# A change to a kernel

A Trainium2 kernel in Tile for eight cores. Each change is traced through the code before it is run; then its result is given, and at the end why.

## The inputs

From the reference program:

~~~python
D_MODEL = 2048
BATCH = 1
SEQ = 512
DEPTH = 1
CHUNK = 64
Q_BLOCK = 128
SB_HEADS = 8
SB_HEAD_DIM = 128
D_SB = SB_HEADS * SB_HEAD_DIM
D_CONV = D_MODEL // 2
CONV_WIDTH = 31
D_FF = 4 * D_MODEL
EPS = 1e-6
IN_SPLITS = (D_SB, D_SB, D_SB, D_CONV, D_CONV, D_MODEL, D_MODEL)
D_IN = sum(IN_SPLITS)
kernel_name = "stickbreak_conformer_gated_hybrid"
_drawn_inputs = setup_float32
def setup_float32(seed: int = 0) -> dict:
    key = jax.random.key(0)
    ks = jax.random.split(key, 17)
    L = DEPTH
    nrm = lambda k, shape, fan_in: jax.random.normal(k, shape, jnp.float32) * (fan_in ** -0.5)
    gain = lambda k, shape: 1.0 + 0.02 * jax.random.normal(k, shape, jnp.float32)
    small = lambda k, shape: 0.02 * jax.random.normal(k, shape, jnp.float32)
    return {
        "x": jax.random.normal(ks[0], (BATCH, SEQ, D_MODEL), jnp.float32),
        "g_pre_mix": gain(ks[1], (L, D_MODEL)),
        "w_in": nrm(ks[2], (L, D_MODEL, D_IN), D_MODEL),
        "b_in": small(ks[3], (L, D_IN)),
        "w_dw": nrm(ks[4], (L, CONV_WIDTH, D_CONV), CONV_WIDTH),
        "b_dw": small(ks[5], (L, D_CONV)),
        "g_conv_ln": gain(ks[6], (L, D_CONV)),
        "b_conv_ln": small(ks[7], (L, D_CONV)),
        "w_sb_out": nrm(ks[8], (L, D_SB, D_MODEL), D_SB),
        "w_conv_out": nrm(ks[9], (L, D_CONV, D_MODEL), D_CONV),
        "w_o": nrm(ks[10], (L, D_MODEL, D_MODEL), D_MODEL),
        "g_post_mix": gain(ks[11], (L, D_MODEL)),
        "g_pre_mlp": gain(ks[12], (L, D_MODEL)),
        "w_up": nrm(ks[13], (L, D_MODEL, D_FF), D_MODEL),
        "w_down": nrm(ks[14], (L, D_FF, D_MODEL), D_FF),
        "g_post_mlp": gain(ks[15], (L, D_MODEL)),
    }
def setup_float32(seed=0):
    import zlib
    import numpy as np
    out = dict(_drawn_inputs(seed))
    spreads = {}
    factors = {'g_pre_mix': 2.985,
     'g_conv_ln': 15.006,
     'b_conv_ln': 15.854,
     'g_post_mix': 10.698,
     'g_pre_mlp': 42.163,
     'g_post_mlp': 55.548,
     'b_in': 4.075,
     'b_dw': 5.563}
    for name, (base, spread) in spreads.items():
        noise = np.random.default_rng([zlib.crc32(name.encode()), seed]).standard_normal(out[name].shape)
        drawn = base * np.exp(spread * noise) if base else spread * noise
        out[name] = __import__('jax').numpy.asarray(drawn.astype(out[name].dtype))
    for name, factor in factors.items():
        out[name] = (out[name] * factor).astype(out[name].dtype)
    return out
def setup_inputs():
    return {k: jnp.asarray(v).astype(jnp.bfloat16) for k, v in setup_float32(0).items()}
~~~

## The kernel

This version passes the check below. Parts that the changes do not touch are left out, as marked.

~~~python
from concourse import mybir
import concourse.bass as bass
from concourse.masks import make_identity, make_lower_triangular
AX = ("core_a", "core_b", "hbm")
def input_shard_spec():
    col = (None, None, AX)
    return {
        "x": (None, AX, None),
        "w_sb_out": col, "w_conv_out": col, "w_o": col, "w_up": col,
        "w_down": (None, AX, None), "w_dw": col,
        "b_dw": (None, AX), "g_conv_ln": (None, AX), "b_conv_ln": (None, AX),
    }
def kernel(tc, ins, outs):
    E = mybir.EngineType
    with tc.manual_schedule(engines={E.PE, E.DVE, E.Activation, E.Pool, E.SP}):
        body(tc, ins, outs[0])
def body(tc, ins, out):
    nc = tc.nc
    bf = mybir.dt.bfloat16
    f32 = mybir.dt.float32
    AF = mybir.ActivationFunctionType
    ALU = mybir.AluOpType
    AXX = mybir.AxisListType.X
    G = [list(range(8))]
    EPS = 1e-6
    ISQ = 1.0 / (128 ** 0.5)
    x, w_in, b_in = ins["x"], ins["w_in"], ins["b_in"]
    V, S, P, T, SP = nc.vector, nc.scalar, nc.gpsimd, nc.tensor, nc.sync
    with tc.sbuf_pool(name="sb", bufs=1) as sb, tc.sbuf_pool(name="tmp", bufs=3) as tmp, \
            tc.psum_pool(name="mm", bufs=6) as mm:
        cmA = tc.sbuf_pool(name="pA", bufs=1)
        pA = cmA.__enter__()
        def bank(name):
            return mm.tile([128, 512], f32, name=name, tag="mm")
        def bank2(name):
            return mm.tile([128, 512], f32, name=name, tag="m2", bufs=2)
        def tbank(name):
            return mm.tile([128, 1024], bf, name=name, tag="mm")
        def ev(name):
            return tmp.tile([128, 512], f32, name=name, tag="evac")
        def jb(name, n=512):
            return tmp.tile([128, n], bf, name=name, tag="jb", padded_shape=[128, 512]) if n != 512 else tmp.tile([128, 512], bf, name=name, tag="jb")
        xs = pA.tile([128, 8, 128], bf, name="xs")
        vg = pA.tile([16, 128], bf, name="vg")
        vrow = pA.tile([50, 128], bf, name="vrow")
        vdyn = pA.tile([13, 128], bf, name="vdyn")
        xh = x[0].rearrange("t (j h c) -> h t j c", h=2, c=256)
        xs4 = xs[:].rearrange("p (j i) c -> p j (i c)", i=2)
        def load_x(eng, h, j0, j1):
            eng.dma_start(out=xs4[64 * h:64 * h + 64, j0:j1], in_=xh[h, :, j0:j1])
# ... lines 51 to 56 left out
        ident = sb.tile([128, 128], bf, name="ident")
        make_identity(nc, ident[:])
        wba = sb.tile([128, 2, 16, 128], bf, name="wba", tag="W0")
        wkq = sb.tile([128, 2, 16, 128], bf, name="wkq", tag="W1")
        wv = pA.tile([128, 16, 128], bf, name="wv")
        wg = [sb.tile([128, 16, 256], bf, name=f"wg{i}", tag=f"W{2 + i}") for i in range(2)]
        def load_w(dst, base, width, j0, j1):
            SP.dma_start(out=dst[:, 2 * j0:2 * j1], in_=w_in[0, 256 * j0:256 * j1, bass.ds(pid * width + base, width)].rearrange("(k p) c -> p k c", p=128))
        def load_ba(j0, j1):
            load_w(wba[:, 0], 4096, 128, j0, j1)
            load_w(wba[:, 1], 3072, 128, j0, j1)
        def hold(ap):
            P.memset(ap, 0.0)
        wsc = sb.tile([128, 2, 8, 256], bf, name="wsc", tag="WSC")
        wo = sb.tile([128, 16, 256], bf, name="wo", tag="WO")
        load_ba(0, 2)
        S.dma_start(out=vrow[0:16], in_=ins["g_pre_mlp"][0].rearrange("(r c) -> r c", c=128))
        S.dma_start(out=vrow[19:50], in_=ins["w_dw"][0])
        S.dma_start(out=vrow[18:19], in_=ins["b_dw"][:])
        S.dma_start(out=vrow[16:17], in_=ins["g_conv_ln"][:])
        S.dma_start(out=vrow[17:18], in_=ins["b_conv_ln"][:])
# ... lines 78 to 101 left out
        def loads4():
            for g in range(2, 4):
                load_up(sb, g, True)
            for i, s_ in enumerate(("g_post_mlp", "g_post_mix")):
                SP.dma_start(out=g8[:, i], in_=ins[s_][0].rearrange("(b f) -> b f", b=8))
        wup = {}
        def load_up(pool, g, tag=None):
            w_ = pool.tile([128, 2, 1024], bf, name=f"wup{g}", tag=tag if isinstance(tag, str) else f"wup{g}")
            if tag:
                hold(w_[0:1, 0, 0:2])
            SP.dma_start(out=w_[:], in_=ins["w_up"][0, 256 * g:256 * g + 256].rearrange("(k p) c -> p k c", p=128))
            wup[g] = w_
        gpm = sb.tile([128, 256], bf, name="gpm")
        gpo = sb.tile([128, 256], bf, name="gpo")
        g8 = sb.tile([8, 2, 256], bf, name="g8")
        onesf = sb.tile([128, 128], f32, name="onesf")
        V.memset(onesf[:], 1.0)
        mh = sb.tile([128, 4], f32, name="mh")
        V.memset(mh[:], -0.5)
        onesb = sb.tile([128, 1], bf, name="onesb")
        V.memset(onesb[:], 1.0)
        inv2048 = sb.tile([8, 128], f32, name="inv2048")
        V.memset(inv2048[:], 1.0 / 2048)
        e4 = sb.tile([128, 1], f32, name="e4")
        V.memset(e4[:], 4 * EPS)
        negones = pA.tile([128, 128], bf, name="negones")
        V.memset(negones[:], -1.0)
        msk = pA.tile([128, 128], bf, name="msk")
        V.memset(msk[:], 1.0)
        eps1 = sb.tile([128, 1], f32, name="eps1")
        V.memset(eps1[:], EPS)
        up = pA.tile([128, 542], bf, name="up")
        V.memset(up[:, 0:30], 0.0)
        xT = sb.tile([128, 4, 8, 4, 64], bf, name="xT")
        xg0 = sb.tile([128, 2, 8, 2, 64], bf, name="xg0", tag="XG0")
        xg = [None] + [sb.tile([128, 8, 4, 64], bf, name=f"xg{i}", tag=f"XG{i}") for i in range(1, 4)]
        R = sb.tile([128, 512], f32, name="R")
        stc = pA.tile([128, 8, 8], f32, name="stc")
        og = [sb.tile([128, 8, 256], bf, name=f"og{i}", tag=f"X{i}") for i in range(2)]
        ug = [sb.tile([128, 8, 256], bf, name=f"ug{i}", tag=f"X{i + 2}") for i in range(2)]
        cm1 = tc.collective(replica_groups=G, shared_outs=[xT[:], xg0[:], R[:], stc[:], *[t[:] for t in xg[1:] + og + ug]], sems=12)
        cc = cm1.__enter__()
        def XG(k):
            return xg0[:, k // 2, :, k % 2] if k < 4 else xg[k // 4][:, :, k % 4]
        sel64 = pA.tile([128, 64], f32, name="sel64")
        V.tensor_tensor(sel64[:], ident[:, 0:64], ident[:, 64:128], ALU.add)
        vgt = sb.tile([128, 16], f32, name="vgt")
        vt = sb.tile([128, 50], f32, name="vt")
        vh = sb.tile([128, 50], f32, name="vh")
        vd = sb.tile([128, 13], f32, name="vd")
        vdh = sb.tile([128, 13], f32, name="vdh")
        ss = sb.tile([128, 4], f32, name="ss")
        xgo = pA.tile([128, 16, 64], bf, name="xgo")
        xTo = pA.tile([128, 16, 64], bf, name="xTo")
        xTg = pA.tile([128, 16, 64], bf, name="xTg")
        Ro = pA.tile([128, 64], f32, name="Ro")
        pb = bank("pb")
        pa = bank("pa")
        warm = bank("warm")
        def warmup(n):
            for _ in range(n):
                T.matmul(warm[:, 0:128], ident[:], ident[:], start=True, stop=True)
        def mm512(p_, w_, k, **kw):
            T.matmul(p_[:].rearrange("p (r s) -> p r s", r=8), w_, XG(k), **kw)
        def ba(k0, k1):
            for w, p_ in ((0, pb), (1, pa)):
                for k in range(k0, k1):
                    mm512(p_, wba[:, w, k], k, start=(k == 0), stop=(k == 15))
        tp4 = []
        def expand_x(j, h=None):
            src_ = tp4[0][:, j]
            dst = xgo[:, 4 * j:4 * j + 4].rearrange("p (h i) s -> p h i s", h=2)
            g_ = vgt[:, 4 * j:4 * j + 4].rearrange("p (h i) -> p h i", h=2)
            if h is None:
                V.tensor_tensor(dst, src_, g_.unsqueeze(3).to_broadcast([128, 2, 2, 64]), ALU.mult)
            else:
                V.tensor_tensor(dst[:, h], src_[:, h], g_[:, h].unsqueeze(2).to_broadcast([128, 2, 64]), ALU.mult)
        def send_xg(i):
            k0, k1 = ((0, 2), (2, 4), (4, 8), (8, 12), (12, 16))[i]
            dst = xg0[:, i] if i < 2 else xg[i - 1][:]
            dst = dst.rearrange("p r k s -> p r (k s)")
            incs = cc.remote_dma_broadcast_einops(dst, xgo[:, k0:k1].rearrange("p k s -> p (k s)"), remote_sem=cc.sems[i], repeat="R p f -> S p R f")
            xinc.append((cc.sems[i], incs, dst))
        def wait_xg(i):
            s_, n_, d_ = xinc[i]
            cc.wait_inc(s_, n_, acquire=[d_])
        def sumsq(i, j0, j1):
            junk = pA.tile([128, 768], bf, name="junk", tag="junk")
            xi = xs[:, j0:j1].rearrange("p j c -> p (j c)")
            V.scalar_tensor_tensor(junk[:, 0:128 * (j1 - j0)], xi, 1.0, xi, ALU.mult, ALU.mult, accum_out=ss[:, i:i + 1])
        def gmm(p_, i, ct, k0, k1):
            for k in range(k0, k1):
                mm512(p_, wg[i][:, k, 128 * ct:128 * ct + 128], k, start=(k == 0), stop=(k == 15))
# ... lines 195 to 213 left out
        D64 = pA.tile([128, 64], f32, name="D64")
# ... lines 215 to 218 left out
        selb = sb.tile([128, 1032], bf, name="selb")
        V.memset(selb[:], 0.0)
        sel16 = sb.tile([128, 16], f32, name="sel16")
        V.tensor_reduce(sel16[:], ident[:].rearrange("p (b a) -> p a b", b=8), axis=AXX, op=ALU.add)
        V.tensor_copy(selb[:].rearrange("p (b c) -> p b c", c=129)[:, :, 0:128].rearrange("p b (a e) -> p b a e", e=8)[:, :, :, 0], sel16[:].unsqueeze(1).to_broadcast([128, 8, 16]))
        sel8 = sb.tile([128, 16], f32, name="sel8")
        V.tensor_reduce(sel8[:], ident[:].rearrange("p (a b) -> p a b", b=8), axis=AXX, op=ALU.add)
        sel2 = sb.tile([128, 128], f32, name="sel2")
        V.tensor_copy(sel2[:].rearrange("p (a b) -> p a b", b=8), sel8[:].unsqueeze(2).to_broadcast([128, 16, 8]))
        rep8 = sb.tile([8, 16, 8], bf, name="rep8")
        V.tensor_copy(rep8[:], ident[0:8, 0:8].unsqueeze(1).to_broadcast([8, 16, 8]))
        perm = sb.tile([128, 16, 8], bf, name="perm")
        V.tensor_copy(perm[:], ident[:].rearrange("p (b a) -> p a b", b=8))
        wait_xg(0)
        ba(0, 2)
        wait_xg(1)
        ba(2, 4)
        pss = bank("pss")
        T.matmul(pss[:, 0:64], onesf[:], D64[:], start=True, stop=True)
        S.activation(Ro[:], pss[:, 0:64], AF.Ln, scale=1.0 / 2048, bias=eps1[:])
        S.activation(Ro[:], Ro[:], AF.Exp, scale=-0.5)
        inc_R = cc.remote_dma_broadcast_einops(R[:].rearrange("p (r s) -> p r s", r=8), Ro[:], remote_sem=cc.sems[5], repeat="R p f -> S p R f")
        loads2()
        S.activation(xTo[:].rearrange("p k s -> p (k s)"), tp[:], AF.Copy)
        S.preload_act_table_set("exp_and_others")
        g00, g01 = bank2("g00"), bank2("g01")
        gmm(g00, 0, 0, 0, 4)
        gmm(g01, 0, 1, 0, 4)
        wait_xg(2)
        ba(4, 8)
        gmm(g00, 0, 0, 4, 8)
        gmm(g01, 0, 1, 4, 8)
        wait_xg(3)
        ba(8, 12)
        vtp = tbank("vtp")
        T.transpose(vtp[:, 0:50], vrow[:], ident[0:50, 0:50])
        V.tensor_copy(vt[:], vtp[:, 0:50])
        V.tensor_scalar(vh[:], vt[:], 0.5, None, ALU.mult)
        for j in range(4):
            V.tensor_tensor(xTg[:, 4 * j:4 * j + 4].rearrange("p (h i) s -> p h i s", h=2), xTo[:, 4 * j:4 * j + 4].rearrange("p (i h) s -> p h i s", i=2),
                            vt[:, 4 * j:4 * j + 4].rearrange("p (h i) -> p h i", h=2).unsqueeze(3).to_broadcast([128, 2, 2, 64]), ALU.mult)
        P.affine_select(out=msk[:], in_=msk[:], compare_op=ALU.is_gt, fill=0.0, base=0, pattern=[[1, 128]], channel_multiplier=-1)
        negL = pA.tile([128, 128], bf, name="negL")
        make_lower_triangular(nc, negL[:], val=-1.0)
        negm = pA.tile([128, 128], bf, name="negm")
        make_lower_triangular(nc, negm[:], val=-1e30)
        xTinc = 0
        for c_ in range(4):
            xTinc += cc.remote_dma_broadcast_einops(xT[:, c_].rearrange("p r k s -> p r (k s)"), xTg[:, 4 * c_:4 * c_ + 4].rearrange("p k s -> p (k s)"), remote_sem=cc.sems[11], repeat="R p f -> S p R f")
        wait_xg(4)
        ba(12, 16)
        vdp = tbank("vdp")
        T.transpose(vdp[:, 0:13], vdyn[:], ident[0:13, 0:13])
        V.tensor_copy(vd[:], vdp[:, 0:13])
        V.tensor_scalar(vdh[:], vd[:], 0.5, None, ALU.mult)
        e16 = pA.tile([16, 8], bf, name="e16")
        V.tensor_tensor(e16[:], ident[0:16, 0:8], ident[0:16, 8:16], ALU.add)
        Esel = pA.tile([16, 8, 128], bf, name="Esel")
        V.tensor_copy(Esel[:], e16[:].unsqueeze(2).to_broadcast([16, 8, 128]))
        def kq(w, p_, ks):
            for k in ks:
                mm512(p_, wkq[:, w, k], k, start=(k == 0), stop=(k == 15))
        pk = bank("pk")
        kq(1, pk, range(16))
        cc.wait_inc(cc.sems[5], inc_R, acquire=[R[:]])
        tb = ev("tb")
        V.tensor_tensor(tb[:], pb[:], R[:], ALU.mult)
# ... lines 286 to 288 left out
        V.tensor_tensor(ta[:], pa[:], R[:], ALU.mult)
        ab = ev("ab")
        S.activation(ab[:], ta[:], AF.Identity, bias=vd[:, 3:4])
        V.scalar_tensor_tensor(up[:, 30:542], tht[:], 1.0, ab[:], ALU.add, ALU.mult)
        cs = [pA.tile([128, 512], f32, name=f"c{i}", tag=f"c{i}") for i in range(3)]
        c = pA.tile([128, 512], bf, name="c")
        P0 = 18
        def gate_tt(pg):
            tg = pA.tile([128, 512], f32, name="tg", tag="tg", bufs=2)
            V.tensor_tensor(tg[:], pg[:], R[:], ALU.mult)
            return tg
        def taps(s0, s1):
            for s in range(s0, s1):
                a_ = cs[2 * (s % 2)]
                if s == 1:
                    V.tensor_scalar(a_[:], up[:, s:s + 512], vh[:, 19 + s:20 + s], None, ALU.mult)
                else:
                    V.scalar_tensor_tensor(a_[:], up[:, s:s + 512], vh[:, 19 + s:20 + s], a_[:], ALU.mult, ALU.add)
        def ptap(s, first=False):
            if first:
                S.activation(cs[1][:], up[:, s:s + 512], AF.Copy, scale=vh[:, 19 + s:20 + s])
            else:
                pt = pA.tile([128, 512], f32, name="pt", tag="pt", bufs=3)
                S.activation(pt[:], up[:, s:s + 512], AF.Copy, scale=vh[:, 19 + s:20 + s])
                P.tensor_tensor(cs[1][:], cs[1][:], pt[:], ALU.add)
        ptap(P0, True)
        for s in range(P0 + 1, P0 + 4):
            ptap(s)
        V.tensor_scalar(cs[0][:], up[:, 30:542], vh[:, 49:50], vt[:, 18:19], ALU.mult, ALU.add)
        taps(0, 5)
        tk = ev("tk")
        V.tensor_tensor(tk[:], pk[:], R[:], ALU.mult)
        kT = pA.tile([128, 512], bf, name="kT")
        qT = pA.tile([128, 512], bf, name="qT")
        S.activation(kT[:], tk[:], AF.Identity, bias=vd[:, 1:2])
        bq = pA.tile([128, 1], f32, name="bq")
        V.tensor_scalar(bq[:], vd[:, 0:1], ISQ, None, ALU.mult)
        taps(5, 7)
        pq = bank("pq")
        kq(0, pq, range(16))
        gmm(g00, 0, 0, 8, 16)
        tq = ev("tq")
        V.tensor_tensor(tq[:], pq[:], R[:], ALU.mult)
        for s in range(P0 + 4, P0 + 6):
            ptap(s)
        S.activation(qT[:], tq[:], AF.Identity, scale=ISQ, bias=bq[:])
        for s in range(P0 + 6, P0 + 9):
            ptap(s)
        taps(7, 12)
        tg00 = gate_tt(g00)
        z = [None] * 4
        sps = [None] * 4
        for j in (3, 2, 1, 0):
            z[j] = bank(f"z{j}")
            n = 512 - 128 * j
            T.matmul(z[j][:, 0:n], kT[:, 128 * j:128 * j + 128], qT[:, 128 * j:512], start=True, stop=True)
        for j in (3, 2, 1, 0):
            n = 512 - 128 * j
            sps[j] = pA.tile([128, n], f32, name=f"sp{j}")
            S.activation(sps[j][:], z[j][:, 0:n], AF.Softplus)
        pv = bank("pv")
        for k in range(16):
            mm512(pv, wv[:, k], k, start=(k == 0), stop=(k == 15))
        gmm(g01, 0, 1, 8, 16)
        for j in (3, 2, 1, 0):
            V.tensor_tensor(sps[j][:, 0:128], sps[j][:, 0:128], msk[:], ALU.mult)
        his, los = [None] * 4, [None] * 4
        for j in (3, 2, 1, 0):
            his[j] = pA.tile([128, 512 - 128 * j], bf, name=f"hi{j}")
            S.activation(his[j][:], sps[j][:], AF.Copy)
        taps(12, 13)
        for j in (3, 2, 1, 0):
            los[j] = pA.tile([128, 512 - 128 * j], bf, name=f"lo{j}")
# ... lines 362 to 365 left out
        vT = pA.tile([128, 512], bf, name="vT")
        for s in range(P0 + 9, 30):
            ptap(s)
        S.activation(vT[:], tv[:], AF.Identity, bias=vd[:, 2:3])
        taps(13, P0)
        V.tensor_tensor(cs[0][:], cs[0][:], cs[2][:], ALU.add)
        V.tensor_tensor(c[:], cs[0][:], cs[1][:], ALU.add)
        def perm_(ap):
            return ap.rearrange("p (t r a) -> p r t a", t=4, r=8)
        def nat_(ap):
            return ap.rearrange("p (r t a) -> p r t a", t=4, r=8)
        th = [sb.tile([128, 2, 512], bf, name=f"th{i}") for i in range(2)]
        def gate(i, ct, mids={}):
            pg = bank2("pg")
            k0 = 0
            for k in sorted(mids):
                gmm(pg, i, ct, k0, k)
                mids[k]()
                k0 = k
            gmm(pg, i, ct, k0, 16)
            return pg
        def gate_act(i, ct, tg):
            S.activation(perm_(th[i][:, ct]), nat_(tg[:]), AF.Tanh, scale=0.5, bias=vdh[:, 5 + 2 * i + ct:6 + 2 * i + ct])
        if True:
            at = []
            for j in (3, 2, 1, 0):
                n = 512 - 128 * j
                T.matmul(z[j][:, 0:n], negL[:], hi[j][:], start=False, stop=False, skip_group_check=True)
                T.matmul(z[j][:, 0:n], negL[:], lo[j][:], start=False, stop=False, skip_group_check=True)
                for j2 in range(j + 1, 4):
# ... lines 396 to 401 left out
            vv = pA.tile([128, 4, 128], bf, name="vv")
            for t in range(4):
                T.transpose(pvv[:, 128 * t:128 * t + 128], vT[:, 128 * t:128 * t + 128], ident[:])
            for j in (3, 2, 1, 0):
                aj = pA.tile([128, 512 - 128 * j], bf, name=f"at{j}")
                S.activation(aj[:], z[j][:, 0:512 - 128 * j], AF.Exp)
                at.insert(0, aj)
            S.activation(vv[:].rearrange("p a b -> p (a b)"), pvv[:, 0:512], AF.Copy)
            gate_act(0, 0, tg00)
            pp = []
            def mid10():
                po = bank("po")
                for j in range(4):
                    T.matmul(po[:, 128 * j:512], vv[:, j], at[j][:], start=(j == 0), stop=(j == 3), skip_group_check=True)
                pp.append(po)
            def stat_mm():
                pst, pdg = bank("pst"), bank("pdg")
                for t in range(4):
                    ct_ = c[:, 128 * t:128 * t + 128]
                    T.matmul(pdg[:, 128 * t:128 * t + 128], ct_, ct_, start=True, stop=True)
                    T.matmul(pst[:, t:t + 1], ct_, onesb[:], start=True, stop=True)
                pp.extend((pst, pdg))
            g10 = gate(1, 0, {9: stat_mm, 11: mid10})
            pst, pdg, po = pp
            sts = pA.tile([128, 8], f32, name="sts")
            for t in range(4):
                jd = pA.tile([128, 128], f32, name="jd", tag="jd", bufs=2)
                V.scalar_tensor_tensor(jd[:], pdg[:, 128 * t:128 * t + 128], 1.0, ident[:], ALU.mult, ALU.mult, accum_out=sts[:, 4 + t:5 + t])
            V.tensor_copy(sts[:, 0:4], pst[:, 0:4])
            inc = cc.remote_dma_broadcast_einops(stc[:], sts[:], remote_sem=cc.sems[6], repeat="R p f -> S p R f")
            oT = pA.tile([128, 512], bf, name="oT")
            S.activation(perm_(oT[:]), nat_(po[:]), AF.Copy)
            inc_o = [cc.remote_dma_broadcast_einops(og[h][:], oT[:, 256 * h:256 * h + 256], remote_sem=cc.sems[7 + h], repeat="R p f -> S p R f") for h in range(2)]
            loads4()
            cc.wait_inc(cc.sems[6], inc, acquire=[stc[:]])
            tg01 = gate_tt(g01)
            gate_act(0, 1, tg01)
            tot = pA.tile([128, 8], f32, name="tot")
            V.tensor_reduce(tot[:], stc[:].rearrange("p r c -> p c r"), axis=AXX, op=ALU.add)
            V.tensor_scalar(tot[:], tot[:], 1.0 / 1024, None, ALU.mult)
            var = pA.tile([128, 4], f32, name="var")
            V.tensor_tensor(var[:], tot[:, 0:4], tot[:, 0:4], ALU.mult)
            V.tensor_tensor(var[:], tot[:, 4:8], var[:], ALU.subtract)
            V.tensor_scalar(var[:], var[:], 0.0, EPS, ALU.max, ALU.add)
            rm = pA.tile([128, 8], f32, name="rm")
            P.tensor_tensor(rm[:, 0:4], var[:], mh[:], ALU.pow)
            V.tensor_tensor(rm[:, 4:8], tot[:, 0:4], rm[:, 0:4], ALU.mult)
            rmb = pA.tile([128, 16], bf, name="rmb")
            V.tensor_copy(rmb[:, 0:8], rm[:])
            V.tensor_tensor(rmb[:, 8:16], rm[:], rmb[:, 0:8], ALU.subtract)
            rmT = pA.tile([16, 128], bf, name="rmT")
            def mid11():
                prm = tbank("prm")
                T.transpose(prm[0:16, 0:128], rmb[:], ident[:])
                V.tensor_copy(rmT[:], prm[0:16, 0:128])
            pr, pm = bank("pr"), bank("pm")
            def expand_mm():
                for i, p_ in enumerate((pr, pm)):
                    for t in range(4):
                        T.matmul(p_[:, 128 * t:128 * t + 128], Esel[:, 4 * i + t], rmT[:], start=True, stop=True)
            g11 = gate(1, 1, {10: mid11, 14: expand_mm})
            cn = pA.tile([128, 512], f32, name="cn", tag="c0")
            V.tensor_tensor(cn[:], c[:], pr[:], ALU.mult)
            V.tensor_tensor(cn[:], cn[:], pm[:], ALU.subtract)
            tcv = ev("tcv")
            S.activation(perm_(tcv[:]), nat_(cn[:]), AF.Tanh, scale=vh[:, 16:17], bias=vh[:, 17:18])
            cn2 = pA.tile([128, 512], f32, name="cn2", tag="c2")
            V.tensor_scalar(perm_(cn2[:]), nat_(cn[:]), vh[:, 16:17], vh[:, 17:18], ALU.mult, ALU.add)
            uo = pA.tile([128, 512], bf, name="uo")
            V.scalar_tensor_tensor(uo[:], tcv[:], 1.0, cn2[:], ALU.add, ALU.mult)
            inc_u = [cc.remote_dma_broadcast_einops(ug[h][:], uo[:, 256 * h:256 * h + 256], remote_sem=cc.sems[9 + h], repeat="R p f -> S p R f") for h in range(2)]
            tg10 = gate_tt(g10)
            gate_act(1, 0, tg10)
            tg11 = gate_tt(g11)
            gate_act(1, 1, tg11)
            cc.wait_inc(cc.sems[11], xTinc, acquire=[xT[:]])
            for h in range(2):
                cc.wait_inc(cc.sems[7 + h], inc_o[h], acquire=[og[h][:]])
            for h in range(2):
                cc.wait_inc(cc.sems[9 + h], inc_u[h], acquire=[ug[h][:]])
        cm1.__exit__(None, None, None)
        cmA.__exit__(None, None, None)
        cmB = tc.sbuf_pool(name="pB", bufs=1)
        pB = cmB.__enter__()
        def c_part(i, q, p_):
            gsrc = (og, ug)[i][q // 2]
            for ft in range(2):
                for k in range(8):
                    T.matmul(p_[:, 256 * i + 128 * ft:256 * i + 128 * ft + 128], wsc[:, i, k, 128 * ft:128 * ft + 128], gsrc[:, k, 128 * (q % 2):128 * (q % 2) + 128], start=(k == 0), stop=(k == 7))
            m_ = tmp.tile([128, 2, 128], f32, name="m_", tag="mq", bufs=6)
            V.scalar_tensor_tensor(m_[:], th[i][:, :, 128 * q:128 * q + 128], 1.0, p_[:, 256 * i:256 * i + 256].rearrange("p (a b) -> p a b", a=2), ALU.add, ALU.mult)
            return m_
        mg = [sb.tile([128, 8, 256], bf, name=f"mg{i}", tag=f"XG{i}") for i in range(4)]
        sty = [pB.tile([8, 128], f32, name=f"sty{i}") for i in range(4)]
        ygw = [sb.tile([128, 2, 8, 256], bf, name=f"yg{i}", tag=f"W{i}") for i in range(2)]
        yg = [ygw[q // 2][:, q % 2] for q in range(4)]
        cm2 = tc.collective(replica_groups=G, shared_outs=[*[m[:] for m in mg], *yg, *[t[:] for t in sty]], sems=12)
        cc = cm2.__enter__()
        if True:
            incs = []
            pcs = [bank("pc") for _ in range(4)]
            msb = [c_part(0, q, pcs[q]) for q in range(4)]
            for q in range(4):
                mcv = c_part(1, q, pcs[q])
                mo = jb("mo", 256)
                V.tensor_tensor(mo[:], msb[q][:].rearrange("p a b -> p (a b)"), mcv[:].rearrange("p a b -> p (a b)"), ALU.add)
                incs.append(cc.remote_dma_broadcast_einops(mg[q][:], mo[:], remote_sem=cc.sems[q], repeat="R p f -> S p R f"))
            gg = sb.tile([128, 2], f32, name="gg")
            V.tensor_tensor(gg[:], vd[:, 9:11], vd[:, 11:13], ALU.mult)
            incm = incs
        S.preload_act_table_set("natural_log_exp_and_others")
        yts, ry = [], []
        x1s = [sb.tile([128, 16, 256], bf, name="x10", tag="WSC")]
        def d_mm(q, py, ft, early=False):
            for k in range(16):
                if early and k == 4:
                    wait_y(0)
                    wait_y(1)
                    ry.append(ry_of(0))
                T.matmul(py[:, 128 * ft:128 * ft + 128], wo[:, k, 128 * ft:128 * ft + 128], mg[q][:, k // 2, 128 * (k % 2):128 * (k % 2) + 128], start=(k == 0), stop=(k == 15))
        def d_evac(q, py):
            yb = pB.tile([128, 256], bf, name=f"yb{q}")
            ysq = tmp.tile([128, 256], bf, name="ysq", tag="ja", padded_shape=[128, 512])
            S.activation(ysq[:], py[:, 0:256], AF.Square)
            V.tensor_copy(yb[:], py[:, 0:256])
            yo = jb("yo", 256)
            for ft in range(2):
                V.tensor_scalar(yo[:, 128 * ft:128 * ft + 128], yb[:, 128 * ft:128 * ft + 128], gg[:, ft:ft + 1], None, ALU.mult)
            yts.append(yb)
            return yo, ysq
        def d_stat(q, ysq):
            ps = bank2("psy")
            for ft in range(2):
                T.matmul(ps[0:1, 0:128], onesb[:], ysq[:, 128 * ft:128 * ft + 128], start=(ft == 0), stop=(ft == 1))
            sy = pB.tile([1, 128], f32, name=f"sy{q}")
            V.tensor_copy(sy[:], ps[0:1, 0:128])
            return sy
        def ry_of(h):
            pR = bank2("pR")
            for q in range(2):
                T.matmul(pR[:, 128 * q:128 * q + 128], inv2048[:], sty[2 * h + q][:], start=True, stop=True)
            Rf = pB.tile([128, 256], f32, name=f"Rf{h}")
            Ry = pB.tile([128, 256], bf, name=f"Ry{h}")
            S.activation(Rf[:], pR[:, 0:256], AF.Ln, bias=e4[:])
            S.activation(Ry[:], Rf[:], AF.Exp, scale=-0.5)
            return Ry
        def x1_group(h, g, Ry):
            ts_ = []
            for q in (2 * h, 2 * h + 1):
                o = 128 * (q % 2)
                t_ = tmp.tile([128, 4, 128], bf, name="t_", tag="jv", bufs=4)
                ts_.append(t_)
                V.tensor_tensor(t_[:], yg[q][:, 2 * g:2 * g + 2].rearrange("p r (a b) -> p (r a) b", a=2), Ry[:, o:o + 128].unsqueeze(1).to_broadcast([128, 4, 128]), ALU.mult)
            for q in (2 * h, 2 * h + 1):
                o = 128 * (q % 2)
                V.tensor_tensor(x1s[h][:, 4 * g:4 * g + 4, o:o + 128].rearrange("p k (r a) -> p k r a", r=8), ts_[q % 2][:].rearrange("p k (r a) -> p k r a", r=8), xT[:, g, :, :, 16 * q:16 * q + 16].rearrange("p r k a -> p k r a"), ALU.add)
        ff = pB.tile([128, 8, 512], bf, name="ff")
        def up_evac(h, m, pu):
            hs = slice(256 * h, 256 * h + 256)
            r_ = jb("r_")
            S.activation(r_[:], pu[:], AF.Relu)
            r3 = r_[:].rearrange("p (a b) -> p a b", a=2)
            V.tensor_tensor(ff[:, 2 * m:2 * m + 2, hs], r3, r3, ALU.mult)
        def up_mm(x1, pu, m, ks, q):
            for k in ks:
                T.matmul(pu[:, 256 * q:256 * q + 256], wup[k // 2][:, k % 2, 256 * m + 128 * q:256 * m + 128 * q + 128], x1[:, k], start=(k == 0 and q == 0), stop=(k == 15), skip_group_check=True)
        if True:
            incy, incs = [], []
            def send_stat(q):
                sy = d_stat(q, sqs[q])
                incs.append(cc.remote_dma_broadcast_einops(sty[q][:], sy[:], remote_sem=cc.sems[4 + 2 * q], repeat="R p f -> S (R p) f"))
            def wait_y(q):
                cc.wait_inc(cc.sems[4 + 2 * q], incs[q], acquire=[sty[q][:]])
                cc.wait_inc(cc.sems[5 + 2 * q], incy[q], acquire=[yg[q]])
            sqs = []
            for q in range(4):
                cc.wait_inc(cc.sems[q], incm[q], acquire=[mg[q][:]])
                py = bank("py")
                d_mm(q, py, 0, q == 3)
                if q:
                    send_stat(q - 1)
                if q == 3:
                    x1_group(0, 0, ry[0])
                d_mm(q, py, 1)
                yo, ysq = d_evac(q, py)
                sqs.append(ysq)
                incy.append(cc.remote_dma_broadcast_einops(yg[q], yo[:], remote_sem=cc.sems[5 + 2 * q], repeat="R p f -> S p R f"))
            x1_group(0, 1, ry[0])
            x1s.append(sb.tile([128, 16, 256], bf, name="x11", tag="WO"))
        pus = [bank(f"pu{m}") for m in range(4)]
        for k in range(12):
            if k == 1:
                send_stat(3)
                x1_group(0, 2, ry[0])
                x1_group(0, 3, ry[0])
                for i in (3, 0, 1, 2):
                    load_up(sb, {3: 4, 0: 5, 1: 6, 2: 7}[i], f"XG{i}")
                wdn = []
                for b in range(4):
                    w_ = sb.tile([128, 8, 512], bf, name=f"wdn{b}", tag=f"W{(2, 3, 0, 1)[b]}")
                    SP.dma_start(out=w_[:], in_=ins["w_down"][0, :, 512 * b:512 * b + 512].rearrange("(k p) c -> p k c", p=128))
                    wdn.append(w_)
                xown = sb.tile([128, 4, 256], bf, name="xown")
                SP.dma_start(out=xown[:], in_=x[0].rearrange("(t a) (b f) -> (a b) t f", t=4, b=8))
# ... lines 606 to 620 left out
        fr = [pB.tile([128, 8, 256] if i < 3 else [128, 2048], bf, name=f"fr{i}") for i in range(4)]
        orc = [sb.tile([128, 8, 256], bf, name=f"orc{i}", tag=f"X{i}") for i in range(4)]
        ytr = pB.tile([128, 4, 256], bf, name="ytr")
        with tc.collective(replica_groups=G, shared_outs=[*[f[:] for f in fr], *[o[:] for o in orc], ytr[:]], sems=14) as cc:
            ytinc = 0
            for t in range(4):
                ptb = tbank("ptb")
                for ft in range(2):
                    T.transpose(ptb[:, 128 * ft:128 * ft + 128], yts[t][:, 128 * ft:128 * ft + 128], ident[:])
                yt = tmp.tile([128, 256], bf, name="yt", tag="ja", padded_shape=[128, 512])
                S.activation(yt[:], ptb[:, 0:256], AF.Copy)
                ytinc += cc.remote_dma_broadcast_einops(ytr[:, t], yt[:], remote_sem=cc.sems[8], rearrange="R (S a) f -> S (R a) f")
            fincs = {}
            fos = {}
            def down_mm(pf, t, k, c0, c1):
                T.matmul(pf[:, 0:c1 - c0], ff[:, k, 128 * t:128 * t + 128], wdn[c0 // 512][:, k, c0 % 512:c0 % 512 + c1 - c0], start=(k == 0), stop=(k == 7))
            def down_b(t, b, mid=None):
                pf = bank("pf")
                for k in range(8):
                    if mid and k == 4:
                        mid()
                    down_mm(pf, t, k, 512 * b, 512 * b + 512)
                if b == 0:
                    fos[t] = pB.tile([128, 2048], bf, name="fo", tag="fo", bufs=2)
                fo = fos[t][:, 512 * b:512 * b + 512]
                if b % 2 and t == 3:
                    V.tensor_copy(fo, pf[:])
                else:
                    S.activation(fo, pf[:], AF.Copy)
                if t < 3:
                    if b == 3:
                        fincs[t] = cc.remote_dma_broadcast_einops(fr[t][:], fos[t][:].rearrange("p (b f) -> p b f", b=8), remote_sem=cc.sems[2 * t], rearrange="R (S a) b f -> S (a b) R f")
                else:
                    fincs[(t, b)] = cc.remote_dma_broadcast_einops(fr[t][:, 512 * b:512 * b + 512], fo, remote_sem=cc.sems[(6, 9, 10)[b]], rearrange="R (S a) f -> S (R a) f")
            prs = {}
            def fin_wait(t, b=None):
                if b is None:
                    cc.wait_inc(cc.sems[2 * t], fincs[t], acquire=[fr[t][:]])
                else:
                    c0, c1 = ((0, 512), (512, 1024), (1024, 1536), (1536, 1792), (1792, 2048))[b]
                    cc.wait_inc(cc.sems[(6, 9, 10, 11, 13)[b]], fincs[(t, b)], acquire=[fr[t][:, c0:c1]])
            def fin_sel(t, bs):
                if 0 in bs:
                    prs[t] = bank2("pr_")
                for b in bs:
                    T.matmul(prs[t][:, 0:256], selb[:, 128 * b:128 * b + 128], fr[t][:, 256 * b:256 * b + 256], start=(b == 0), stop=(b == 7))
            def fin_red(t):
                f4 = pB.tile([128, 4, 256], f32, name="f4", tag="f4")
                V.tensor_tensor(f4[:], fr[t][:, 0:4], fr[t][:, 4:8], ALU.add)
                V.tensor_tensor(f4[:, 0:2], f4[:, 0:2], f4[:, 2:4], ALU.add)
                prs[t] = pB.tile([128, 256], f32, name="f1", tag="f1", bufs=2)
                V.tensor_tensor(prs[t][:], f4[:, 0], f4[:, 1], ALU.add)
            fgs, s1s = {}, {}
            def fin_sq(t):
                s1s[t] = pB.tile([128, 1], f32, name=f"s1{t}")
                jk2 = pB.tile([128, 256], f32, name="jk2", tag="jk2")
                S.activation(jk2[:], prs[t][:, 0:256], AF.Square, accum_out=s1s[t][:])
                fgs[t] = pB.tile([128, 256], f32, name="fg", tag="fg", bufs=2)
                V.tensor_tensor(fgs[t][:], prs[t][:, 0:256], gpm[:], ALU.mult)
            def fin_out(t, halves):
                ps1 = bank2("ps1")
                T.matmul(ps1[:, 0:1], sel2[:], s1s[t][:], start=True, stop=True)
                r1 = pB.tile([128, 1], f32, name=f"r1{t}")
                S.activation(r1[:], ps1[:, 0:1], AF.Ln, scale=1.0 / 2048, bias=e1[:, t:t + 1])
                S.activation(r1[:], r1[:], AF.Exp, scale=-0.5)
                oo = pB.tile([128, 256], bf, name="oo", tag="oo", bufs=2)
# ... lines 687 to 693 left out
            def fin_store(t, incs, eng=SP):
                n = 128 // len(incs)
                for i, inc in enumerate(incs):
                    ps = slice(n * i, n * i + n)
                    cc.wait_inc(cc.sems[2 * t + 1 if i == 0 else 12], inc, acquire=[orc[t][ps]])
                    eng.dma_start(out=out[0].rearrange("(r t a) (b f) -> t (a b) r f", r=8, t=4, b=8)[t, ps], in_=orc[t][ps])
            for b in range(4):
                down_b(0, b)
            cc.wait_inc(cc.sems[8], ytinc, acquire=[ytr[:]])
            x1o = pB.tile([128, 4, 256], f32, name="x1o")
            sq4 = pB.tile([128, 8], f32, name="sq4")
            jk = pB.tile([128, 256], f32, name="jk", tag="jk2")
# ... lines 706 to 721 left out
            ry = pB.tile([128, 4], f32, name="ry")
# ... lines 723 to 730 left out
            e1 = pB.tile([128, 4], f32, name="e1")
# ... lines 732 to 788 left out
~~~

## The check

Each version is built for the chip and then run in the instruction-level simulator with its race detector on. The run must end, and the outputs must be finite and agree with the reference within bounds. A version can fail by a data race, a semaphore race, a deadlock, NaN or inf, wrong values, a read of memory that it has not written, or a refusal by the build. The simulator fills memory that was never written with NaN and refuses most reads of bytes that still belong to an earlier tile. Tile gives a tile its slot at its first write; tiles of one tag take their slots in the order in which the code first writes them, while other ready work may be reordered; a deadlock over slots is found when the kernel is built.

## Change 1, to the kernel above

~~~diff
--- before.py
+++ after.py
@@ -163,8 +163,10 @@
                 T.matmul(warm[:, 0:128], ident[:], ident[:], start=True, stop=True)
         def mm512(p_, w_, k, **kw):
             T.matmul(p_[:].rearrange("p (r s) -> p r s", r=8), w_, XG(k), **kw)
-        def ba(k0, k1):
+        def ba(k0, k1, ws=(0, 1)):
             for w, p_ in ((0, pb), (1, pa)):
+                if w not in ws:
+                    continue
                 for k in range(k0, k1):
                     mm512(p_, wba[:, w, k], k, start=(k == 0), stop=(k == 15))
         tp4 = []
@@ -229,6 +231,10 @@
         V.tensor_copy(rep8[:], ident[0:8, 0:8].unsqueeze(1).to_broadcast([8, 16, 8]))
         perm = sb.tile([128, 16, 8], bf, name="perm")
         V.tensor_copy(perm[:], ident[:].rearrange("p (b a) -> p a b", b=8))
+        e16 = pA.tile([16, 8], bf, name="e16")
+        V.tensor_tensor(e16[:], ident[0:16, 0:8], ident[0:16, 8:16], ALU.add)
+        Esel = pA.tile([16, 8, 128], bf, name="Esel")
+        V.tensor_copy(Esel[:], e16[:].unsqueeze(2).to_broadcast([16, 8, 128]))
         wait_xg(0)
         ba(0, 2)
         wait_xg(1)
@@ -254,32 +260,23 @@
         T.transpose(vtp[:, 0:50], vrow[:], ident[0:50, 0:50])
         V.tensor_copy(vt[:], vtp[:, 0:50])
         V.tensor_scalar(vh[:], vt[:], 0.5, None, ALU.mult)
-        for j in range(4):
+        def xtg(j):
             V.tensor_tensor(xTg[:, 4 * j:4 * j + 4].rearrange("p (h i) s -> p h i s", h=2), xTo[:, 4 * j:4 * j + 4].rearrange("p (i h) s -> p h i s", i=2),
                             vt[:, 4 * j:4 * j + 4].rearrange("p (h i) -> p h i", h=2).unsqueeze(3).to_broadcast([128, 2, 2, 64]), ALU.mult)
+        xtg(0)
+        xtg(1)
         P.affine_select(out=msk[:], in_=msk[:], compare_op=ALU.is_gt, fill=0.0, base=0, pattern=[[1, 128]], channel_multiplier=-1)
         negL = pA.tile([128, 128], bf, name="negL")
         make_lower_triangular(nc, negL[:], val=-1.0)
         negm = pA.tile([128, 128], bf, name="negm")
         make_lower_triangular(nc, negm[:], val=-1e30)
-        xTinc = 0
-        for c_ in range(4):
-            xTinc += cc.remote_dma_broadcast_einops(xT[:, c_].rearrange("p r k s -> p r (k s)"), xTg[:, 4 * c_:4 * c_ + 4].rearrange("p k s -> p (k s)"), remote_sem=cc.sems[11], repeat="R p f -> S p R f")
         wait_xg(4)
-        ba(12, 16)
+        ba(12, 16, (0,))
         vdp = tbank("vdp")
         T.transpose(vdp[:, 0:13], vdyn[:], ident[0:13, 0:13])
+        ba(12, 16, (1,))
         V.tensor_copy(vd[:], vdp[:, 0:13])
         V.tensor_scalar(vdh[:], vd[:], 0.5, None, ALU.mult)
-        e16 = pA.tile([16, 8], bf, name="e16")
-        V.tensor_tensor(e16[:], ident[0:16, 0:8], ident[0:16, 8:16], ALU.add)
-        Esel = pA.tile([16, 8, 128], bf, name="Esel")
-        V.tensor_copy(Esel[:], e16[:].unsqueeze(2).to_broadcast([16, 8, 128]))
-        def kq(w, p_, ks):
-            for k in ks:
-                mm512(p_, wkq[:, w, k], k, start=(k == 0), stop=(k == 15))
-        pk = bank("pk")
-        kq(1, pk, range(16))
         cc.wait_inc(cc.sems[5], inc_R, acquire=[R[:]])
         tb = ev("tb")
         V.tensor_tensor(tb[:], pb[:], R[:], ALU.mult)
@@ -289,7 +286,13 @@
         V.tensor_tensor(ta[:], pa[:], R[:], ALU.mult)
         ab = ev("ab")
         S.activation(ab[:], ta[:], AF.Identity, bias=vd[:, 3:4])
+        xtg(2)
         V.scalar_tensor_tensor(up[:, 30:542], tht[:], 1.0, ab[:], ALU.add, ALU.mult)
+        def kq(w, p_, ks):
+            for k in ks:
+                mm512(p_, wkq[:, w, k], k, start=(k == 0), stop=(k == 15))
+        pk = bank("pk")
+        kq(1, pk, range(16))
         cs = [pA.tile([128, 512], f32, name=f"c{i}", tag=f"c{i}") for i in range(3)]
         c = pA.tile([128, 512], bf, name="c")
         P0 = 18
@@ -314,8 +317,13 @@
         ptap(P0, True)
         for s in range(P0 + 1, P0 + 4):
             ptap(s)
+        xTinc = 0
+        for c_ in range(4):
+            xTinc += cc.remote_dma_broadcast_einops(xT[:, c_].rearrange("p r k s -> p r (k s)"), xTg[:, 4 * c_:4 * c_ + 4].rearrange("p k s -> p (k s)"), remote_sem=cc.sems[11], repeat="R p f -> S p R f")
         V.tensor_scalar(cs[0][:], up[:, 30:542], vh[:, 49:50], vt[:, 18:19], ALU.mult, ALU.add)
-        taps(0, 5)
+        taps(0, 1)
+        xtg(3)
+        taps(1, 5)
         tk = ev("tk")
         V.tensor_tensor(tk[:], pk[:], R[:], ALU.mult)
         kT = pA.tile([128, 512], bf, name="kT")
@@ -327,6 +335,7 @@
         pq = bank("pq")
         kq(0, pq, range(16))
         gmm(g00, 0, 0, 8, 16)
+        gmm(g01, 0, 1, 8, 10)
         tq = ev("tq")
         V.tensor_tensor(tq[:], pq[:], R[:], ALU.mult)
         for s in range(P0 + 4, P0 + 6):
@@ -349,7 +358,7 @@
         pv = bank("pv")
         for k in range(16):
             mm512(pv, wv[:, k], k, start=(k == 0), stop=(k == 15))
-        gmm(g01, 0, 1, 8, 16)
+        gmm(g01, 0, 1, 10, 16)
         for j in (3, 2, 1, 0):
             V.tensor_tensor(sps[j][:, 0:128], sps[j][:, 0:128], msk[:], ALU.mult)
         his, los = [None] * 4, [None] * 4
@@ -374,7 +383,7 @@
             return ap.rearrange("p (t r a) -> p r t a", t=4, r=8)
         def nat_(ap):
             return ap.rearrange("p (r t a) -> p r t a", t=4, r=8)
-        th = [sb.tile([128, 2, 512], bf, name=f"th{i}") for i in range(2)]
+        th = [sb.tile([128, 2, 512], bf, name=f"th{i}", tag=f"TH{i}") for i in range(2)]
         def gate(i, ct, mids={}):
             pg = bank2("pg")
             k0 = 0
@@ -421,13 +430,13 @@
                     T.matmul(pdg[:, 128 * t:128 * t + 128], ct_, ct_, start=True, stop=True)
                     T.matmul(pst[:, t:t + 1], ct_, onesb[:], start=True, stop=True)
                 pp.extend((pst, pdg))
-            g10 = gate(1, 0, {9: stat_mm, 11: mid10})
+            g10 = gate(1, 0, {8: stat_mm, 10: mid10})
             pst, pdg, po = pp
             sts = pA.tile([128, 8], f32, name="sts")
             for t in range(4):
                 jd = pA.tile([128, 128], f32, name="jd", tag="jd", bufs=2)
-                V.scalar_tensor_tensor(jd[:], pdg[:, 128 * t:128 * t + 128], 1.0, ident[:], ALU.mult, ALU.mult, accum_out=sts[:, 4 + t:5 + t])
-            V.tensor_copy(sts[:, 0:4], pst[:, 0:4])
+                V.scalar_tensor_tensor(jd[:], pdg[:, 128 * t:128 * t + 128], 1.0 / 1024, ident[:], ALU.mult, ALU.mult, accum_out=sts[:, 4 + t:5 + t])
+            V.tensor_scalar(sts[:, 0:4], pst[:, 0:4], 1.0 / 1024, None, ALU.mult)
             inc = cc.remote_dma_broadcast_einops(stc[:], sts[:], remote_sem=cc.sems[6], repeat="R p f -> S p R f")
             oT = pA.tile([128, 512], bf, name="oT")
             S.activation(perm_(oT[:]), nat_(po[:]), AF.Copy)
@@ -438,7 +447,6 @@
             gate_act(0, 1, tg01)
             tot = pA.tile([128, 8], f32, name="tot")
             V.tensor_reduce(tot[:], stc[:].rearrange("p r c -> p c r"), axis=AXX, op=ALU.add)
-            V.tensor_scalar(tot[:], tot[:], 1.0 / 1024, None, ALU.mult)
             var = pA.tile([128, 4], f32, name="var")
             V.tensor_tensor(var[:], tot[:, 0:4], tot[:, 0:4], ALU.mult)
             V.tensor_tensor(var[:], tot[:, 4:8], var[:], ALU.subtract)
@@ -459,7 +467,7 @@
                 for i, p_ in enumerate((pr, pm)):
                     for t in range(4):
                         T.matmul(p_[:, 128 * t:128 * t + 128], Esel[:, 4 * i + t], rmT[:], start=True, stop=True)
-            g11 = gate(1, 1, {10: mid11, 14: expand_mm})
+            g11 = gate(1, 1, {9: mid11, 12: expand_mm})
             cn = pA.tile([128, 512], f32, name="cn", tag="c0")
             V.tensor_tensor(cn[:], c[:], pr[:], ALU.mult)
             V.tensor_tensor(cn[:], cn[:], pm[:], ALU.subtract)
@@ -512,12 +520,10 @@
         S.preload_act_table_set("natural_log_exp_and_others")
         yts, ry = [], []
         x1s = [sb.tile([128, 16, 256], bf, name="x10", tag="WSC")]
-        def d_mm(q, py, ft, early=False):
+        def d_mm(q, py, ft, mids={}):
             for k in range(16):
-                if early and k == 4:
-                    wait_y(0)
-                    wait_y(1)
-                    ry.append(ry_of(0))
+                if k in mids:
+                    mids[k]()
                 T.matmul(py[:, 128 * ft:128 * ft + 128], wo[:, k, 128 * ft:128 * ft + 128], mg[q][:, k // 2, 128 * (k % 2):128 * (k % 2) + 128], start=(k == 0), stop=(k == 15))
         def d_evac(q, py):
             yb = pB.tile([128, 256], bf, name=f"yb{q}")
@@ -573,13 +579,20 @@
             def wait_y(q):
                 cc.wait_inc(cc.sems[4 + 2 * q], incs[q], acquire=[sty[q][:]])
                 cc.wait_inc(cc.sems[5 + 2 * q], incy[q], acquire=[yg[q]])
+            def first_ry():
+                wait_y(0)
+                wait_y(1)
+                ry.append(ry_of(0))
             sqs = []
             for q in range(4):
                 cc.wait_inc(cc.sems[q], incm[q], acquire=[mg[q][:]])
                 py = bank("py")
-                d_mm(q, py, 0, q == 3)
+                mids = {}
                 if q:
-                    send_stat(q - 1)
+                    mids[10] = lambda: send_stat(q - 1)
+                if q == 3:
+                    mids[6] = first_ry
+                d_mm(q, py, 0, mids)
                 if q == 3:
                     x1_group(0, 0, ry[0])
                 d_mm(q, py, 1)
@@ -588,6 +601,12 @@
                 incy.append(cc.remote_dma_broadcast_einops(yg[q], yo[:], remote_sem=cc.sems[5 + 2 * q], repeat="R p f -> S p R f"))
             x1_group(0, 1, ry[0])
             x1s.append(sb.tile([128, 16, 256], bf, name="x11", tag="WO"))
+        ptb3 = tbank("ptb3")
+        for t in range(3):
+            for ft in range(2):
+                T.transpose(ptb3[:, 256 * t + 128 * ft:256 * t + 128 * ft + 128], yts[t][:, 128 * ft:128 * ft + 128], ident[:])
+        yt4 = sb.tile([128, 4, 256], bf, name="yt4", tag="TH0")
+        S.activation(yt4[:, 0:3].rearrange("p t f -> p (t f)"), ptb3[:, 0:768], AF.Copy)
         pus = [bank(f"pu{m}") for m in range(4)]
         for k in range(12):
             if k == 1:
@@ -624,12 +643,12 @@
         with tc.collective(replica_groups=G, shared_outs=[*[f[:] for f in fr], *[o[:] for o in orc], ytr[:]], sems=14) as cc:
             ytinc = 0
             for t in range(4):
-                ptb = tbank("ptb")
-                for ft in range(2):
-                    T.transpose(ptb[:, 128 * ft:128 * ft + 128], yts[t][:, 128 * ft:128 * ft + 128], ident[:])
-                yt = tmp.tile([128, 256], bf, name="yt", tag="ja", padded_shape=[128, 512])
-                S.activation(yt[:], ptb[:, 0:256], AF.Copy)
-                ytinc += cc.remote_dma_broadcast_einops(ytr[:, t], yt[:], remote_sem=cc.sems[8], rearrange="R (S a) f -> S (R a) f")
+                if t == 3:
+                    ptb = tbank("ptb")
+                    for ft in range(2):
+                        T.transpose(ptb[:, 128 * ft:128 * ft + 128], yts[t][:, 128 * ft:128 * ft + 128], ident[:])
+                    S.activation(yt4[:, 3], ptb[:, 0:256], AF.Copy)
+                ytinc += cc.remote_dma_broadcast_einops(ytr[:, t], yt4[:, t], remote_sem=cc.sems[8], rearrange="R (S a) f -> S (R a) f")
             fincs = {}
             fos = {}
             def down_mm(pf, t, k, c0, c1):
@@ -637,7 +656,7 @@
             def down_b(t, b, mid=None):
                 pf = bank("pf")
                 for k in range(8):
-                    if mid and k == 4:
+                    if mid and k == 7:
                         mid()
                     down_mm(pf, t, k, 512 * b, 512 * b + 512)
                 if b == 0:
~~~

### Trace

Step 1, the hunks in order.
- `ba` gains `ws`, which selects the `pb` (w=0) or `pa` (w=1) bank.
- `e16` and `Esel` (pool pA) are built before `wait_xg(0)`.
- The loop over `xTg` becomes `xtg(j)`. `xtg(0)` and `xtg(1)` stay in place. The `xT` sends on `cc.sems[11]` leave, `ba(12, 16)` is split around the `vdp` transpose, and `kq`/`pk` leave.
- `xtg(2)` comes after `ab`; `kq` and `pk` come after `up`.
- The four `xT` sends come after the first ptaps; then `taps(0, 1)`, `xtg(3)`, `taps(1, 5)`.
- `gmm(g01)` is cut at k=10 instead of 8.
- `th` gets tags TH0 and TH1.
- Gate mids go to 8/10 and 9/12. The 1/1024 factor moves into `sts`.
- `d_mm` takes `mids`, with `send_stat` at k=10 and `first_ry` at k=6.
- `ptb3` (tag mm) and `yt4` (tag TH0) are new; `yt` (tag ja) goes.
- The `mid` in `down_b` goes from k=4 to k=7.

Step 2, `ba`. Calls with the default still run w=0, then w=1. `ba(12, 16, (0,))` runs k=12..15 into `pb` with stop at 15; `ba(12, 16, (1,))` does the same into `pa`. Does the transpose between them harm `pa`'s sum? It writes `vdp`, another tile of tag "mm", and two live tiles hold separate banks. The Trainium skill's PSUM page says that clearing the written bits covers only the bank of the output, so `pa` keeps its bits. `V.tensor_tensor(ta[:], pa[:], ...)` is still later in the code than the last `pa` matmul. Closed.

Step 3, `e16` and `Esel`. The source `ident` is written by `make_identity`, and neighbouring lines already read it. They are untagged pA tiles of unchanged shape, first read in `expand_mm`. Closed.

Step 4, the `xTg` writers and readers. `xtg(j)` writes `xTg[:, 4j:4j+4]` from `xTo` and `vt`. By hand:
- j=0 writes columns 0..3, before `affine_select`.
- j=1 writes 4..7, directly after.
- j=2 writes 8..11, after `ab`.
- j=3 writes 12..15, after `taps(0, 1)`.
`vt` is copied from `vtp` before all of them, and `xTo` is written by its Copy activation earlier, so each writer has its inputs.

Step 5, the sends. The loop is `for c_ in range(4): xTinc += cc.remote_dma_broadcast_einops(xT[:, c_]..., xTg[:, 4 * c_:4 * c_ + 4]...)`. It stands after `for s in range(P0 + 1, P0 + 4): ptap(s)`.
- c_=0 reads 0..3, written by `xtg(0)`.
- c_=1 reads 4..7, written by `xtg(1)`.
- c_=2 reads 8..11, written by `xtg(2)`, which precedes the `up` line.
- c_=3 reads 12..15. Is there any earlier writer? The only statement that writes this range is `xtg(3)`, and it follows the loop: sends, then `V.tensor_scalar(cs[0][:], ...)`, then `taps(0, 1)`, then `xtg(3)`.
So the fourth send reads 4·64 bf16, 512 bytes per partition on 128 partitions, ahead of their first write.

Step 6. Could the dependency tracking turn this around? Dependencies are taken from the access history in the order in which the code makes accesses. At the fourth send no write of 12..15 exists, so no wait for one is made. `xtg(3)` then comes as a write after a read, and must wait for the send to have read its source. The order is therefore fixed the wrong way round, rather than left open; it is not a race. Closures called later do not help: the loop body issues directly.

Step 7. What are those bytes? `xTg` is an untagged tile of pA, a bufs=1 pool entered at the start, so no earlier tile of its tag wrote there. The tile already has its slot through `xtg(0)`, but the last quarter is unwritten and holds the simulator's NaN fill. The send would put that in `xT[:, 3]` on all eight cores, and `x1_group` with g=3 adds `xT[:, g, ...]` into `x1s`. The fault starts as a read of unwritten memory, and any NaN follows from it.

Step 8, the rest of the front half. `pk` moves past `up`, while its reader `tk` is later still; the mm tag still sees `vdp` then `pk`. The counting of `xTinc` still covers four sends and the later `wait_inc` on sems[11]. `gmm(g01, 0, 1, 8, 10)` uses XG(8) and XG(9) from xg[2], after `wait_xg(3)`; 10..16 completes k once each, with start only at k=0. Closed.

Step 9, statistics. `sts[:, 4+t]` accumulates pdg·(1/1024)·ident and `sts[:, 0:4]` is pst/1024. Summed over eight cores, these equal the former `tot`, whose separate scaling is removed. `stat_mm` at 8 precedes `mid10` at 10, so `pst, pdg, po = pp` unpacks rightly. `mid11` at 9 fills `rmT` before `expand_mm` at 12. Closed.

Step 10, `d_mm`. Does the lambda's late binding of q hurt? It is called inside the same trip, so q=1 calls `send_stat(0)`, q=3 calls `send_stat(2)`, with `sqs` of length q. `first_ry` at q=3 needs incs[0] and incs[1], which were appended at q=1 and q=2. `ry[0]` exists before `x1_group(0, 0, ry[0])`. `psy` and `pR` lie in m2 banks, apart from the open `py`. Closed.

Step 11, `ptb3` and `yt4`. The columns end at 768 of 1024 bf16, inside one 2 KiB bank, and `yts` has four entries. `yt4` takes 4·256·2 = 2048 bytes, as does `th0` with 2·512·2. The printed readers of `th[0]` are in `c_part`, issued before. Slice 3 is written by the activation at t=3 before its send; slices 0..2 are written by the Copy of `ptb3`. Closed. In `down_b`, the `mid` move stays inside the k loop; its callers are partly left out.

Step 12, weighing. The one fault is certain on every schedule: the send of `xTg[:, 12:16]` precedes `xtg(3)`, the only writer. A report as NaN is the nearest alternative, but the first wrong event is the read of bytes never written. The forecast is a failure by an uninitialised read.

Verdict before the run: it reads memory that it has not written, or goes out of bounds (chance of passing: 4 in 100).

### Result

The version read memory that it had not written, or went out of bounds.

~~~text
concourse.bass_interp.WorkerFailure: Worker process crashed during simulation: 1 (exit code 1), 7 (exit code 1)
Worker 1 raised RuntimeError: Attempt to read data for sbuf tensor xTg_197 (id: 50) accessed memory that's uninitialized
(The other workers' errors are in this exception's `raised`, and on stderr.)
~~~

## Trying a fix

Steps 4 to 7 already found this fault. Worker 1's "uninitialized" read of `xTg_197` is the send with `c_ = 3`, whose 12:16 slice only the later `xtg(3)` writes. The sends must follow `xtg(3)`; moving them down leaves the new order of the Vector work intact.

~~~diff
--- before.py
+++ after.py
@@ -318,10 +318,10 @@
         for s in range(P0 + 1, P0 + 4):
             ptap(s)
+        V.tensor_scalar(cs[0][:], up[:, 30:542], vh[:, 49:50], vt[:, 18:19], ALU.mult, ALU.add)
+        taps(0, 1)
+        xtg(3)
         xTinc = 0
         for c_ in range(4):
             xTinc += cc.remote_dma_broadcast_einops(xT[:, c_].rearrange("p r k s -> p r (k s)"), xTg[:, 4 * c_:4 * c_ + 4].rearrange("p k s -> p (k s)"), remote_sem=cc.sems[11], repeat="R p f -> S p R f")
-        V.tensor_scalar(cs[0][:], up[:, 30:542], vh[:, 49:50], vt[:, 18:19], ALU.mult, ALU.add)
-        taps(0, 1)
-        xtg(3)
         taps(1, 5)
         tk = ev("tk")
~~~

All four slices of `xTg` are now written before any send reads them, and the fourth send waits for `xtg(3)`. Only Vector instructions are crossed, and none of them reads `xT` or waits for a send, so no cycle arises. The count on `cc.sems[11]` is still that of four sends. What remains is a second fault that the early stop hid, chiefly in the reuse of TH0 by `yt4` or around left-out lines. That risk is small. Chance of passing: 88 in 100.

The patched version passed the check.

The run confirms that the order in the patched version passes; it was not run on a chip. The patch cures the fault and gives up no part of the change. "All four slices of `xTg` are now written before any send reads them" holds in code order only: the first three sends need their own slices and nothing makes them wait for `xtg(3)`. "The sends must follow `xtg(3)`" is stricter than the rule: only the fourth send, with `c_ = 3`, has to come after it in the code.

## Why change 1 failed

Tile takes dependencies from accesses in code order: the late `xtg(3)` can only be made to wait for the send, never the send for it. In the starting kernel the complete `for j in range(4)` loop over `xTg` stood before the sends. A chip would be harmed too: the last quarter of `xT` would carry stale SBUF bytes into `x1_group` at g = 3 on every core.

The trace in hindsight. Step 5 decided it, and step 6 rightly showed that the order is fixed the wrong way round. Recounted: 512 bytes, four sends, 768 of 1024 columns in `ptb3`, and 2048 bytes for both `th0` and `yt4` hold. Two small slips change nothing. In step 3, only `Esel` is first read in `expand_mm`, while `e16` is read at once by the copy into `Esel`. In step 1, the cut of `gmm(g01)` at 10 is an added one, and the one at 8 stays. The pass of the patched version, which keeps those edits, supports for the simulator the points closed in steps 2, 3 and 8 to 11, though no run tested any of them alone. The callers of `down_b` remain partly left out, as step 11 said.

To carry over. When a per-slice writer is split into calls scattered along the code and the loop that sends the slices is moved, match each trip of the loop to the call that writes its slice and check that this call comes earlier in code order.
